# Gated causal short convolution followed by three-pattern relative-bias attention

A Trainium2 kernel in Tile, and a series of changes to it. Each change is traced through the code, then its result is given.

The first phase scales `x` by its norm gain, splits it into high and low float32r parts in `h`, and for 16 channel tiles computes four projections in three matmul products each, whose results pass through a three-tap causal convolution and a SiLU gate into `y32`. A second phase projects `y32` back, adds `x`, stores the sum in `x1d` and builds the split `h1` in the buffer that `y32` gave up. The third phase interleaves a list of projection thunks with attention steps for eight head pairs and three patterns, paced by estimated costs, and writes PE's instructions in a fixed order through `tc.manual_schedule`. Softmax uses the row maximum, carried as the minimum of negated scores, and the three patterns are merged when pattern 2 finishes. Tagged buffer pools bound how many tiles are live, and the framework derives waits from tile accesses.

## The inputs

The reference program's inputs, by name, type and shape:

~~~text
x: float32 [1, 1024, 1024]
conv_norm: float32 [1, 1024]
conv_w_in: float32 [1, 1024, 8192]
conv_w: float32 [1, 3, 2048]
conv_w_out: float32 [1, 2048, 1024]
attn_norm: float32 [1, 1024]
attn_w_in: float32 [1, 1024, 10240]
attn_q_gain: float32 [1, 3, 64]
attn_k_gain: float32 [1, 3, 64]
attn_w_out: float32 [1, 1024, 1024]
rel_bias: float32 [32, 48]
~~~

## The kernel

This version passes the check below.

~~~python
import math
from contextlib import ExitStack
import numpy as np
import concourse.bass as bass
import concourse.tile as tile
from concourse import mybir
from concourse._compat import with_exitstack
F32 = mybir.dt.float32
F32R = mybir.dt.float32r
I32 = mybir.dt.int32
AF = mybir.ActivationFunctionType
OP = mybir.AluOpType
AX = mybir.AxisListType
PSUM = bass.MemoryType.PSUM
DRAM = bass.MemoryType.DRAM
P = 128
D = 1024
S = 1024
KT = D // P
HALF = 512
E = 2048
NE = E // P
H = 16
HP = H // 2
G = 3
EPS = 1e-6
NEG = -1.0e30
@with_exitstack
def trunk(ctx: ExitStack, tc: tile.TileContext, a, out):
    nc = tc.nc
    consts = ctx.enter_context(tc.tile_pool(name="consts", bufs=1))
    dram = ctx.enter_context(tc.tile_pool(name="dram", bufs=1, space=DRAM))
    bigp = ctx.enter_context(tc.tile_pool(name="bigp", bufs=1))
    wp = ctx.enter_context(tc.tile_pool(name="wp", bufs=4))
    def const(name, shape):
        t = consts.tile(shape, F32, name=name)
        nc.gpsimd.dma_start(t, a[name])
        return t
    def load_w(src, n=1024):
        lo = wp.tile([P, 1024], F32R, name="wlo", tag="wlo", bufs=3)[:, :n]
        hi = wp.tile([P, 1024], F32R, name="whi", tag="whi", bufs=3)[:, :n]
        raw = wp.tile([P, 1024], F32, name="wraw", tag="wraw", bufs=2)[:, :n]
        nc.sync.dma_start(raw, src)
        nc.scalar.activation(hi, raw, AF.Copy)
        nc.vector.tensor_tensor(lo, raw, hi.bitcast(F32), op=OP.subtract)
        return hi, lo
    def rsqrt(pool, src, n, name, y=None):
        if y is None:
            y = pool.tile([P, n], F32, name=name, tag=name)
        t = pool.tile([P, n], F32, name=name + "t", tag=name + "t")
        nc.vector.tensor_scalar(y.bitcast(I32), src.bitcast(I32), -0.5, 1597463007.0, op0=OP.mult, op1=OP.add)
        for _ in range(3):
            nc.vector.tensor_tensor(t, y, y, op=OP.mult)
            nc.vector.scalar_tensor_tensor(t, t, -0.5, src, op0=OP.mult, op1=OP.mult)
            nc.vector.scalar_tensor_tensor(y, t, 1.5, y, op0=OP.add, op1=OP.mult)
        return y
    g1 = const("conv_norm", [P, KT])
    ident = const("ident", [P, P])
    ones = consts.tile([P, 1], F32, name="ones")
    nc.gpsimd.memset(ones, 1.0)
    ms2 = consts.tile([P, 24], F32, name="ms2")
    sqacc = consts.tile([P, S], F32, name="sqacc")
    def mean_square(pool, acc, ps, n, view):
        for j in range(n):
            nc.tensor.matmul(ps[:, j:j + 1], view(acc, j), ones, start=True, stop=True)
    bigs = ExitStack()
    big = bigs.enter_context(tc.tile_pool(name="big", bufs=1))
    h = big.tile([P, KT, 2, S], F32R, name="h", tag="big")
    y32 = bigp.tile([P, NE, S], F32, name="y32", tag="big")
    x1d = dram.tile([KT, P, S], F32, name="x1d")
    vecd = dram.tile([G, H, 512], F32, name="vecd")
    sk0 = dram.tile([H, P * 385], F32, name="sk0")
    sk1 = dram.tile([H, P * 385], F32, name="sk1")
    sk2 = dram.tile([H, P * 257], F32, name="sk2")
    szd = dram.tile([HP, P, S], F32, name="szd")
    yd = dram.tile([HP, P, S], F32, name="yd")
    od = dram.tile([HP, S, 2, 132], F32, name="od")
    with tc.tile_pool(name="rp", bufs=1) as rp, tc.tile_pool(name="cps", bufs=7, space=PSUM) as cps, \
            tc.tile_pool(name="cst", bufs=1, space=PSUM) as cst:
        R = rp.tile([P, S], F32, name="R")
        R2 = rp.tile([P, S], F32, name="R2")
        def load_x(hf):
            cs = slice(hf * HALF, hf * HALF + HALF)
            for kt in range(KT):
                xt = y32[:, 8 + kt, cs]
                nc.sync.dma_start(xt, a["x"][hf, kt])
                hi, lo = h[:, kt, 0, cs], h[:, kt, 1, cs]
                nc.scalar.activation(hi, xt, AF.Copy, scale=g1[:, kt:kt + 1])
                nc.vector.scalar_tensor_tensor(lo, xt, g1[:, kt:kt + 1], hi.bitcast(F32), op0=OP.mult,
                                               op1=OP.subtract)
                if kt == 0:
                    nc.scalar.activation(sqacc[:, cs], xt, AF.Square)
                else:
                    sq = cp.tile([P, HALF], F32, name="sq", tag="us")
                    nc.scalar.activation(sq, xt, AF.Square)
                    nc.gpsimd.tensor_tensor(sqacc[:, cs], sqacc[:, cs], sq, op=OP.add)
        def row_stats(hf):
            cs = slice(hf * HALF, hf * HALF + HALF)
            ps = cst.tile([P, HALF], F32, name="st", tag="st")
            mean_square(cp, sqacc, ps, 4, lambda t, j: t[:, hf * HALF + j * P:hf * HALF + (j + 1) * P])
            ms = cp.tile([P, 4], F32, name="ms", tag="ms")
            nc.vector.tensor_scalar(ms, ps[:, :4], 1.0 / D, EPS, op0=OP.mult, op1=OP.add)
            rt = rsqrt(cp, ms, 4, "rt")
            pb = cst.tile([P, HALF], F32, name="st", tag="st")
            for j in range(4):
                nc.tensor.transpose(pb[:, j * P:(j + 1) * P], rt[:, j:j + 1].to_broadcast([P, P]), ident)
            nc.scalar.activation(R[:, cs], pb, AF.Copy)
            nc.scalar.activation(R2[:, cs], R[:, cs], AF.Square)
        cw = const("conv_w", [P, NE, 3])
        g2 = const("attn_norm", [P, KT])
        def tables(vp, v):
            if v == 0:
                nc.gpsimd.dma_start(rel[:32], a["rel_bias"])
                nc.gpsimd.memset(rel[32:33], NEG)
            oh = vp.tile([33, 512], F32, name="oh", tag="oh", bufs=1)
            nc.gpsimd.dma_start(oh, a["onehot"][v])
            pv = cst.tile([P, HALF], F32, name="st", tag="st")
            nc.tensor.matmul(pv[:H], rel[:, v * H:(v + 1) * H], oh, start=True, stop=True)
            vs = vp.tile([H, 512], F32, name="vs", tag="vs", bufs=1)
            nc.scalar.activation(vs, pv[:H], AF.Copy)
            nc.gpsimd.dma_start(vecd[v], vs)
        def skew(v, h0):
            sk, w = ((sk0, 384), (sk1, 384), (sk2, 256))[v]
            nc.gpsimd.dma_start(sk[h0:h0 + 4].rearrange("h (i m) -> i h m", m=w + 1)[:, :, :w],
                                vecd[v, h0:h0 + 4][None, :, :w].to_broadcast([P, 4, w]))
        with tc.tile_pool(name="cp", bufs=2) as cp:
            rel = cp.tile([33, G * H], F32, name="rel", tag="rel", bufs=1)
            for e in range(NE):
                if e == 1:
                    for v in range(G):
                        tables(cp, v)
                elif 2 <= e < 14:
                    skew((e - 2) // 4, 4 * ((e - 2) % 4))
                vb = cp.tile([P, 2 + S], F32, name="vb", tag="vb")
                nc.gpsimd.memset(vb[:, 0:2], 0.0)
                us, sz, pB = {}, {}, {}
                W = {}
                def unit(k, hf):
                    evac(k, hf, products(k, hf))
                def products(k, hf):
                    cs = slice(hf * HALF, hf * HALF + HALF)
                    if k not in W:
                        W[k] = load_w(a["conv_w_in"][e, k])
                    whi, wlo = W[k]
                    ps = cps.tile([P, HALF], F32, name="pp", tag="pp")
                    for kt in range(KT):
                        ws = slice(kt * P, kt * P + P)
                        nc.tensor.matmul(ps, whi[:, ws], h[:, kt, 0, cs], start=(kt == 0), stop=False)
                        nc.tensor.matmul(ps, whi[:, ws], h[:, kt, 1, cs], start=False, stop=False)
                        nc.tensor.matmul(ps, wlo[:, ws], h[:, kt, 0, cs], start=False, stop=(kt == KT - 1))
                    return ps
                def evac(k, hf, ps):
                    cs = slice(hf * HALF, hf * HALF + HALF)
                    if k == 0:
                        us[hf] = cp.tile([P, HALF], F32, name="us", tag="us")
                        nc.vector.tensor_tensor(us[hf], ps, R2[:, cs], op=OP.mult)
                    elif k == 1:
                        nc.vector.tensor_tensor(vb[:, 2 + hf * HALF:2 + hf * HALF + HALF], ps, us[hf], op=OP.mult)
                    elif k == 2:
                        zs = cp.tile([P, HALF], F32, name="zs", tag="zs")
                        nc.vector.tensor_tensor(zs, ps, R[:, cs], op=OP.mult)
                        sz[hf] = cp.tile([P, HALF], F32, name="sz", tag="sz")
                        nc.scalar.activation(sz[hf], zs, AF.Silu)
                        nc.gpsimd.tensor_tensor(sz[hf], sz[hf], R[:, cs], op=OP.mult)
                    else:
                        t = cp.tile([P, HALF], F32, name="t", tag="t")
                        o = hf * HALF
                        nc.scalar.activation(t, vb[:, o:o + HALF], AF.Copy, scale=cw[:, e, 0:1])
                        nc.vector.scalar_tensor_tensor(t, vb[:, o + 1:o + 1 + HALF], cw[:, e, 1:2], t, op0=OP.mult,
                                                       op1=OP.add)
                        nc.vector.scalar_tensor_tensor(t, vb[:, o + 2:o + 2 + HALF], cw[:, e, 2:3], t, op0=OP.mult,
                                                       op1=OP.add)
                        nc.vector.tensor_tensor(t, ps, t, op=OP.mult)
                        nc.gpsimd.tensor_tensor(y32[:, e, cs], t, sz[hf], op=OP.mult)
                if e == 0:
                    for hf in range(2):
                        load_x(hf)
                        ps = {k: products(k, hf) for k in range(3)}
                        row_stats(hf)
                        for k in range(3):
                            evac(k, hf, ps[k])
                    unit(3, 0)
                    unit(3, 1)
                else:
                    for k in range(4):
                        for hf in range(2):
                            unit(k, hf)
    yhl = big.tile([P, NE, 2, HALF], F32R, name="yhl", tag="big")
    with tc.tile_pool(name="ops", bufs=7, space=PSUM) as ops, tc.tile_pool(name="op", bufs=3) as op, \
            tc.tile_pool(name="x1p", bufs=10) as x1p:
        x1t = {}
        h1 = None
        def split(hf):
            cs = slice(hf * HALF, hf * HALF + HALF)
            for kt in range(NE):
                hi, lo = yhl[:, kt, 0], yhl[:, kt, 1]
                nc.scalar.activation(hi, y32[:, kt, cs], AF.Copy)
                nc.vector.tensor_tensor(lo, y32[:, kt, cs], hi.bitcast(F32), op=OP.subtract)
        def make_h1(hf, dt):
            cs = slice(hf * HALF, hf * HALF + HALF)
            hi, lo = h1[:, dt, 0, cs], h1[:, dt, 1, cs]
            nc.scalar.activation(hi, x1t[hf, dt], AF.Copy, scale=g2[:, dt:dt + 1])
            nc.vector.scalar_tensor_tensor(lo, x1t[hf, dt], g2[:, dt:dt + 1], hi.bitcast(F32), op0=OP.mult,
                                           op1=OP.subtract)
        for hf in range(2):
            cs = slice(hf * HALF, hf * HALF + HALF)
            split(hf)
            if hf == 1:
                h1 = bigp.tile([P, KT, 2, S], F32R, name="h1", tag="big")
                for dt in range(KT):
                    make_h1(0, dt)
            for dt in range(KT):
                xt = op.tile([P, HALF], F32, name="xr", tag="xr")
                nc.gpsimd.dma_start(xt, a["x"][hf, dt])
                ps = ops.tile([P, HALF], F32, name="pp", tag="pp")
                for c in range(2):
                    whi, wlo = load_w(a["conv_w_out"][dt, c])
                    for k8 in range(8):
                        kt = c * 8 + k8
                        ws = slice(k8 * P, k8 * P + P)
                        nc.tensor.matmul(ps, whi[:, ws], yhl[:, kt, 0], start=(kt == 0), stop=False)
                        nc.tensor.matmul(ps, whi[:, ws], yhl[:, kt, 1], start=False, stop=False)
                        nc.tensor.matmul(ps, wlo[:, ws], yhl[:, kt, 0], start=False, stop=(kt == NE - 1))
                x1 = x1p.tile([P, HALF], F32, name="x1", tag="x1")
                x1t[hf, dt] = x1
                nc.vector.tensor_tensor(x1, ps, xt, op=OP.add)
                nc.gpsimd.dma_start(x1d[dt, :, cs], x1)
                if dt == 0:
                    nc.scalar.activation(sqacc[:, cs], x1, AF.Square)
                else:
                    sq = op.tile([P, HALF], F32, name="sq", tag="sq", bufs=2)
                    nc.scalar.activation(sq, x1, AF.Square)
                    nc.gpsimd.tensor_tensor(sqacc[:, cs], sqacc[:, cs], sq, op=OP.add)
                if hf == 1:
                    make_h1(1, dt)
    bigs.close()
    swap = const("swap", [P, P])
    gain = const("gain", [P, G, 2])
    nc.vector.tensor_scalar(gain[:, :, 0:1], gain[:, :, 0:1], 0.125, None, op0=OP.mult)
    rtok = consts.tile([P, 24], F32, name="rtok")
    er2 = consts.tile([P, 32], F32, name="er2")
    with tc.tile_pool(name="pp", bufs=3, space=PSUM) as pp, tc.tile_pool(name="sp", bufs=2, space=PSUM) as sp, \
            tc.tile_pool(name="ptp", bufs=1, space=PSUM) as ptp, tc.tile_pool(name="opp", bufs=2, space=PSUM) as opp, \
            tc.tile_pool(name="ap", bufs=2) as ap, tc.tile_pool(name="sm", bufs=2) as sm, \
            tc.manual_schedule(engines={mybir.EngineType.PE}):
        def temp(shape):
            t = ap.tile(shape, F32, name="tmp", tag="tmp", bufs=4)
            return t
        def raw_tile():
            t = ap.tile([P, HALF], F32, name="raw", tag="raw", bufs=4)
            return t
        def qk_tile(dt):
            t = ap.tile([P, S], dt, name="qk", tag="qk", bufs=10)
            return t
        R1 = sqacc
        def stats():
            ps = pp.tile([P, HALF], F32, name="pp", tag="pp")
            for g in range(G):
                mean_square(sm, sqacc, ps[:, 8 * g:], 8, lambda t, j: blk(t, g, j))
            nc.vector.tensor_scalar(ms2, ps[:, :24], 1.0 / D, EPS, op0=OP.mult, op1=OP.add)
            rsqrt(sm, ms2, 24, "rt", rtok)
        def spread():
            for hf in range(2):
                pb = pp.tile([P, HALF], F32, name="pp", tag="pp")
                for j in range(4):
                    b = hf * 4 + j
                    nc.tensor.transpose(pb[:, j * P:(j + 1) * P], rtok[:, b:b + 1].to_broadcast([P, P]), ident)
                nc.scalar.activation(R1[:, hf * HALF:(hf + 1) * HALF], pb, AF.Copy)
                pb2 = pp.tile([P, HALF], F32, name="pp", tag="pp")
                for j in range(4):
                    b = hf * 4 + j
                    nc.tensor.transpose(pb2[:, j * P:(j + 1) * P], ms2[:, b:b + 1].to_broadcast([P, P]), ident)
                mt = temp([P, HALF])
                nc.vector.transpose(mt.rearrange("p (c q) -> p c q", q=32), pb2.rearrange("p (c q) -> p c q", q=32))
                nc.vector.tensor_scalar(er2[:, hf * 16:(hf + 1) * 16],
                                        mt.rearrange("p (c q) -> p c q", q=32)[:, :, 0], EPS, None, op0=OP.mult)
        def blk(t, g, b):
            if g == 0:
                return t[:, b * P:(b + 1) * P]
            if g == 1:
                return t.rearrange("p (n s c) -> p c n s", n=2, c=4)[:, b // 2, b % 2]
            return t.rearrange("p (i r) -> p r i", r=8)[:, b]
        items = []
        marks = {}
        def item(load=None):
            it = {"load": load, "thunks": [], "w": None}
            items.append(it)
            return it
        def project(it, load, hfs, done):
            it = item(load) if it is None else it
            def kt_step(hf, kt):
                cs = slice(hf * HALF, hf * HALF + HALF)
                whi, wlo = it["w"]
                if kt == 0:
                    it["ps"] = pp.tile([P, HALF], F32, name="pp", tag="pp")
                ps = it["ps"]
                ws = slice(kt * P, kt * P + P)
                nc.tensor.matmul(ps, whi[:, ws], h1[:, kt, 0, cs], start=(kt == 0), stop=False)
                nc.tensor.matmul(ps, whi[:, ws], h1[:, kt, 1, cs], start=False, stop=False)
                nc.tensor.matmul(ps, wlo[:, ws], h1[:, kt, 0, cs], start=False, stop=(kt == KT - 1))
                if kt == KT - 1:
                    done(hf, ps)
            for hf in hfs:
                for kt in range(KT):
                    it["thunks"].append((0.645, lambda hf=hf, kt=kt: kt_step(hf, kt)))
        def proj_z(hp):
            def done(hf, ps):
                cs = slice(hf * HALF, hf * HALF + HALF)
                zs = temp([P, HALF])
                nc.vector.tensor_tensor(zs, ps, R1[:, cs], op=OP.mult)
                nc.scalar.activation(zs, zs, AF.Silu)
                nc.gpsimd.dma_start(szd[hp, :, cs], zs)
            project(None, lambda: load_w(a["wz"][hp]), (0, 1), done)
        QK = {}
        def proj_qk(hp, g):
            u = {}
            def done(which):
                def f(hf, ps):
                    if "st" not in u:
                        u["st"] = sm.tile([P, 2, 32], F32, name="st", tag="st")
                    raw = raw_tile()
                    u[which, hf] = raw
                    nc.scalar.activation(raw, ps, AF.Copy, scale=gain[:, g, which:which + 1])
                    sq = temp([P, HALF])
                    nc.scalar.activation(sq, ps, AF.Square)
                    nc.vector.tensor_reduce(out=u["st"][:, which, hf * 16:(hf + 1) * 16],
                                            in_=sq.rearrange("p (c q) -> p c q", q=32), op=OP.add, axis=AX.X,
                                            apply_transpose=True)
                return f
            for which in range(2):
                project(None, lambda which=which: load_w(a["wqk"][hp, g, which]), (0, 1), done(which))
            def norm():
                pst = pp.tile([P, HALF], F32, name="pp", tag="pp")
                nc.tensor.matmul(pst[:, :64], swap, u["st"].rearrange("p w c -> p (w c)"), start=True, stop=True)
                ag = sm.tile([P, 2, 32], F32, name="ag", tag="ag")
                nc.vector.scalar_tensor_tensor(ag, pst[:, :64].rearrange("p (w c) -> p w c", w=2), 1.0 / 64,
                                               er2[:, None, :].to_broadcast([P, 2, 32]), op0=OP.mult, op1=OP.add)
                u["ri"] = rsqrt(sm, ag.rearrange("p w c -> p (w c)"), 64, "ri")
                QK[hp, g] = [qk_tile(F32) for _ in range(2)] if g == 2 else [qk_tile(F32R) for _ in range(5)]
            def scale(which, hf):
                lo, up = slice(0, 64), slice(64, 128)
                t = QK[hp, g]
                cs = slice(hf * HALF, hf * HALF + HALF)
                raw = u[which, hf]
                rb = temp([P, HALF])
                nc.vector.transpose(rb.rearrange("p (c q) -> p c q", q=32),
                                    u["ri"][:, which * 32 + hf * 16:which * 32 + (hf + 1) * 16, None]
                                    .to_broadcast([P, 16, 32]))
                if g == 2:
                    nc.gpsimd.tensor_tensor(t[which][:, cs], raw, rb, op=OP.mult)
                    return
                q0, q1, ql, k0, k1 = t
                q0f, q1f, k0f, k1f = (x.bitcast(F32) for x in (q0, q1, k0, k1))
                nc.gpsimd.tensor_tensor(raw, raw, rb, op=OP.mult)
                if which == 0:
                    nc.scalar.activation(q0[lo, cs], raw[lo], AF.Copy)
                    nc.scalar.activation(q0[up, cs], raw[lo], AF.Copy)
                    nc.scalar.activation(q1[lo, cs], raw[up], AF.Copy)
                    nc.scalar.activation(q1[up, cs], raw[up], AF.Copy)
                    nc.vector.tensor_tensor(ql[lo, cs], raw[lo], q0f[lo, cs], op=OP.subtract)
                    nc.vector.tensor_tensor(ql[up, cs], raw[up], q1f[up, cs], op=OP.subtract)
                else:
                    nc.scalar.activation(k0[lo, cs], raw[lo], AF.Copy)
                    nc.scalar.activation(k1[up, cs], raw[up], AF.Copy)
                    nc.vector.tensor_tensor(k0[up, cs], raw[lo], k0f[lo, cs], op=OP.subtract)
                    nc.vector.tensor_tensor(k1[lo, cs], raw[up], k1f[up, cs], op=OP.subtract)
            return [norm] + [lambda w=w, hf=hf: scale(w, hf) for hf in range(2) for w in range(2)]
        VS = {}
        def proj_v(quad, g):
            it = item(lambda: (load_w(a["wv"][quad, g, 0]), load_w(a["wv"][quad, g, 1])))
            wide = {}
            def step(b, kt):
                if (quad, g) not in VS:
                    VS[quad, g] = ap.tile([P, 8, 256], F32, name="V", tag="V")
                V = VS[quad, g]
                if b % 2 == 0 and kt == 0:
                    wide["ps"] = pp.tile([P, 2, 256], F32, name="pp", tag="pp")
                ps = wide["ps"][:, b % 2]
                whi, wlo = it["w"][kt // 4]
                ws = slice((kt % 4) * 256, (kt % 4) * 256 + 256)
                hs, hl = blk(h1[:, kt, 0], g, b), blk(h1[:, kt, 1], g, b)
                nc.tensor.matmul(ps, hs, whi[:, ws], start=(kt == 0), stop=False)
                nc.tensor.matmul(ps, hs, wlo[:, ws], start=False, stop=False)
                nc.tensor.matmul(ps, hl, whi[:, ws], start=False, stop=(kt == KT - 1))
                if kt == KT - 1 and b % 2:
                    for j in (b - 1, b):
                        nc.scalar.activation(V[:, j], wide["ps"][:, j % 2], AF.Copy,
                                             scale=rtok[:, 8 * g + j:8 * g + j + 1])
            for b in range(8):
                for kt in range(KT):
                    it["thunks"].append((0.325, lambda b=b, kt=kt: step(b, kt)))
        flip = [0]
        def copy(dst, src):
            flip[0] += 1
            if flip[0] % 2:
                nc.vector.tensor_copy(dst, src)
            else:
                nc.scalar.activation(dst, src, AF.Copy)
        def attention(hp, g):
            u = {}
            quad = hp // 2
            lo, up = slice(0, 64), slice(64, 128)
            def begin():
                bt = []
                n = 128 if g == 2 else 256
                sk, w = ((sk0, 384), (sk1, 384), (sk2, 256))[g]
                for s in range(2):
                    b0 = ap.tile([P, 256], F32, name="bt", tag="bt", bufs=4)
                    nc.gpsimd.dma_start(b0[:, :n], sk[2 * hp + s, 127:127 + P * w]
                                        .rearrange("(i m) -> i m", m=w)[:, :n])
                    bt.append(b0)
                u["bt"] = bt
                if g == 2:
                    u["or"] = ap.tile([P, 8, 2, 132], F32, name="or", tag="or", bufs=1)
                    nc.gpsimd.dma_start(u["or"], od[hp].rearrange("(i r) g e -> i r g e", r=8))
                    u["sz"] = ap.tile([P, S], F32, name="sz", tag="sz")
                    nc.gpsimd.dma_start(u["sz"], szd[hp])
                u["nl"] = sm.tile([P, 8, 4], F32, name="nl", tag="nl", bufs=3)
            def nml(j, s):
                return u["nl"][:, j, s:s + 1], u["nl"][:, j, 2 + s:3 + s]
            def make(s, js, po_new, po_last, first):
                st = {}
                hs = lo if s == 0 else up
                def A():
                    if first:
                        begin()
                    t = QK[hp, g]
                    ps = sp.tile([P, 4, P], F32, name="ps", tag="ps")
                    xs = ap.tile([P, 4, P], F32, name="xs", tag="xs")
                    st["xs"] = xs
                    st["c"] = []
                    todo = []
                    for n, j in enumerate(js):
                        if g == 2:
                            nc.tensor.matmul(ps[:, n], blk(t[0], 2, j)[hs], blk(t[1], 2, j)[hs], start=True, stop=True)
                            x0, nk, vb = n, 1, [j]
                            bias = u["bt"][s][:, 0:128]
                        else:
                            alone = j == 0 if g == 0 else j % 2 == 0
                            x0, nk = 2 * n, 1 if alone else 2
                            vb = [j] if alone else [j - 1, j]
                            bias = u["bt"][s][:, 128:256] if alone else u["bt"][s]
                            ql, q, k = t[2], t[s], t[3 + s]
                            if g == 0:
                                kv = k[:, 0:256] if alone else k[:, (j - 1) * P:(j + 1) * P]
                            else:
                                kv = k.rearrange("p (m c) -> p c m", c=4)[:, j // 2]
                            out_ = ps[:, x0:x0 + 2]
                            nc.tensor.matmul(out_, blk(q, g, j), kv, start=True, stop=False)
                            nc.tensor.matmul(out_, blk(ql, g, j)[hs], kv[hs], start=False, stop=True)
                        st["c"] += [(x0 + i, j, vb[i], i == 0, i == nk - 1) for i in range(nk)]
                        todo.append((x0, nk, j, bias))
                    for x0, nk, j, bias in todo:
                        nm, L = nml(j, s)
                        x = xs[:, x0:x0 + nk].rearrange("p a b -> p (a b)")
                        nc.vector.tensor_tensor_reduce(out=x, in0=ps[:, x0:x0 + nk].rearrange("p a b -> p (a b)"),
                                                       in1=bias, op0=OP.add, op1=OP.min, scale=-1.0, scalar=3e38,
                                                       accum_out=nm)
                        nc.scalar.activation(x, x, AF.Exp, bias=nm, scale=-1.0, accum_out=L)
                def B():
                    pt = ptp.tile([P, 4, P], F32, name="pt", tag="pt")
                    n = len(st["c"])
                    for i, c in enumerate(st["c"]):
                        nc.tensor.transpose(pt[:, i], st["xs"][:, c[0]], ident)
                    pts = ap.tile([P, 4, P], F32, name="pts", tag="pts")
                    copy(pts[:, :n], pt[:, :n])
                    st["pts"] = pts
                def C():
                    if po_new:
                        u["po"] = opp.tile([P, 4, P], F32, name="po", tag="po")
                    po = u["po"]
                    V = VS[quad, g]
                    c0 = (hp % 2) * 128 + 64 * s
                    for i, (x, j, vb, f, l) in enumerate(st["c"]):
                        nc.tensor.matmul(po[:, j % 4, 64 * s:64 * s + 64], st["pts"][:, i], V[:, vb, c0:c0 + 64],
                                         start=f, stop=l)
                    if po_last:
                        finish(js[-1] // 4)
                return [A, B, C]
            def finish(q):
                if g < 2:
                    ow = ap.tile([P, 4, 132], F32, name="ow", tag="ow", bufs=1)
                    copy(ow[:, :, 0:128], u["po"])
                    nc.gpsimd.tensor_copy(ow[:, :, 128:132], u["nl"][:, 4 * q:4 * q + 4])
                    if g == 0:
                        nc.gpsimd.dma_start(od[hp, :, 0].rearrange("(b t) e -> t b e", b=8)[:, 4 * q:4 * q + 4], ow)
                    else:
                        for c in range(2):
                            nc.gpsimd.dma_start(od[hp, :, 1].rearrange("(n s c) e -> s c n e", n=2, c=4)[:, 2 * q + c],
                                                ow[:, 2 * c:2 * c + 2])
                    return
                r4 = slice(4 * q, 4 * q + 4)
                po, or_, nm, L = u["po"], u["or"], u["nl"][:, :, 0:2], u["nl"][:, :, 2:4]
                f = sm.tile([P, 4, 3, 2], F32, name="f", tag="f")
                den = sm.tile([P, 4, 3, 2], F32, name="den", tag="den")
                mx = sm.tile([P, 4, 1, 2], F32, name="mx", tag="mx")
                nc.vector.tensor_tensor(mx[:, :, 0], or_[:, r4, 0, 128:130], or_[:, r4, 1, 128:130], op=OP.min)
                nc.vector.tensor_tensor(mx[:, :, 0], mx[:, :, 0], nm[:, r4], op=OP.min)
                nc.vector.tensor_tensor(f[:, :, 0:2], mx.to_broadcast([P, 4, 2, 2]), or_[:, r4, :, 128:130],
                                        op=OP.subtract)
                nc.vector.tensor_tensor(f[:, :, 2], mx[:, :, 0], nm[:, r4], op=OP.subtract)
                nc.scalar.activation(f, f, AF.Exp)
                nc.vector.tensor_tensor(den[:, :, 0:2], f[:, :, 0:2], or_[:, r4, :, 130:132], op=OP.mult)
                nc.vector.tensor_tensor(den[:, :, 2], f[:, :, 2], L[:, r4], op=OP.mult)
                nc.vector.tensor_tensor(den[:, :, 0], den[:, :, 0], den[:, :, 1], op=OP.add)
                nc.vector.tensor_tensor(mx[:, :, 0], den[:, :, 0], den[:, :, 2], op=OP.add)
                nc.vector.reciprocal(mx, mx)
                nc.vector.tensor_tensor(f, f, mx.to_broadcast([P, 4, 3, 2]), op=OP.mult)
                oa, ob, oc = temp([P, 4, 2, 64]), temp([P, 4, 2, 64]), temp([P, 4, 2, 64])
                def weigh(eng, o, i, w):
                    eng.tensor_tensor(o, i, f[:, :, w, :, None].to_broadcast([P, 4, 2, 64]), op=OP.mult)
                weigh(nc.vector, oa, po.rearrange("p r (s e) -> p r s e", s=2), 2)
                weigh(nc.gpsimd, ob, or_[:, r4, 0, 0:128].rearrange("p r (s e) -> p r s e", s=2), 0)
                weigh(nc.gpsimd, oc, or_[:, r4, 1, 0:128].rearrange("p r (s e) -> p r s e", s=2), 1)
                nc.gpsimd.tensor_tensor(ob, ob, oc, op=OP.add)
                nc.vector.tensor_tensor(oa, oa, ob, op=OP.add)
                u["oa", q] = oa
            def D(q):
                pt = ptp.tile([P, 4, P], F32, name="pt", tag="pt")
                for rr in range(4):
                    nc.tensor.transpose(pt[:, rr], u["oa", q][:, rr].rearrange("p s e -> p (s e)"), ident)
                yv = u["sz"].rearrange("p (i r) -> p r i", r=8)[:, 4 * q:4 * q + 4]
                nc.vector.tensor_tensor(yv, pt, yv, op=OP.mult)
                if q == 1:
                    nc.gpsimd.dma_start(yd[hp], u["sz"])
            steps = []
            for q in range(2):
                for s in range(2):
                    for js in ([[4 * q, 4 * q + 1, 4 * q + 2, 4 * q + 3]] if g == 2 else
                               [[4 * q, 4 * q + 1], [4 * q + 2, 4 * q + 3]]):
                        first = not steps
                        po_new = s == 0 and js[0] == 4 * q
                        po_last = s == 1 and js[-1] == 4 * q + 3
                        steps.append(make(s, js, po_new, po_last, first))
                        if g == 2 and po_last:
                            steps[-1] += [lambda: None, lambda q=q: D(q)]
            return steps
        units = []
        for quad in range(4):
            for g in range(G):
                for hp in (2 * quad, 2 * quad + 1):
                    units.append((hp, g))
        def place(th, fs, gap):
            for i, f in enumerate(fs):
                th.insert((i + 1) * (gap - 1) + i, (0.15 if i == 0 else 0.0, f))
        pending = None
        for n, (hp, g) in enumerate(units):
            norm = proj_qk(hp, g)
            if pending is not None:
                place(items[pending[0]]["thunks"], pending[1], 4 if pending[2] else 8)
            pending = (len(items), norm, hp % 2 == 1)
            if hp % 2 == 0:
                proj_v(hp // 2, g)
            if n == 0:
                items[1]["thunks"].insert(4, (5.0, stats))
                items[1]["thunks"].append((2.0, spread))
                for i in range(HP):
                    proj_z(i)
            marks[hp, g] = len(items)
        y2 = {}
        def split_y(kt):
            if not y2:
                y2[-1] = bigp.tile([P, KT, 2, S], F32R, name="y2", tag="big")
            hl = y2[-1][:, kt]
            for hf in range(2):
                cs = slice(hf * HALF, hf * HALF + HALF)
                yt = raw_tile()
                nc.sync.dma_start(yt, yd[kt, :, cs])
                nc.scalar.activation(hl[:, 0, cs], yt, AF.Copy)
                nc.vector.tensor_tensor(hl[:, 1, cs], yt, hl[:, 0, cs].bitcast(F32), op=OP.subtract)
        part = {}
        def out1(dt):
            it = item(lambda: load_w(a["wo1"][dt], 768))
            def step(hf, kt):
                cs = slice(hf * HALF, hf * HALF + HALF)
                if dt == 0 and hf == 0 and kt == 0:
                    for i in range(6):
                        split_y(i)
                if hf == 0 and kt == 0:
                    part[dt] = qk_tile(F32)
                    nc.gpsimd.dma_start(part[dt], x1d[dt])
                whi, wlo = it["w"]
                if kt == 0:
                    it["ps"] = pp.tile([P, HALF], F32, name="pp", tag="pp")
                ps = it["ps"]
                ws = slice(kt * P, kt * P + P)
                hl = y2[-1][:, kt]
                nc.tensor.matmul(ps, whi[:, ws], hl[:, 0, cs], start=(kt == 0), stop=False)
                nc.tensor.matmul(ps, whi[:, ws], hl[:, 1, cs], start=False, stop=False)
                nc.tensor.matmul(ps, wlo[:, ws], hl[:, 0, cs], start=False, stop=(kt == 5))
                if kt == 5:
                    nc.vector.tensor_tensor(part[dt][:, cs], ps, part[dt][:, cs], op=OP.add)
            for hf in range(2):
                for kt in range(6):
                    it["thunks"].append((0.645, lambda hf=hf, kt=kt: step(hf, kt)))
        tail = len(items)
        for dt in range(KT):
            out1(dt)
        items[tail]["thunks"][:0] = [x for fn in pending[1] for x in ((1.5, lambda: None), (0.0, fn))]
        flat = []
        ends = {}
        for n, it in enumerate(items):
            if n == 0:
                flat.append((0, lambda it=it: it.update(w=it["load"]())))
            if n + 1 < len(items) and items[n + 1]["load"]:
                flat.append((0, lambda nx=items[n + 1]: nx.update(w=nx["load"]())))
            flat += it["thunks"]
            for k, v in marks.items():
                if v == n:
                    ends[k] = sum(c for c, _ in flat)
        pos = [0, 0.0]
        def fill(to):
            while pos[0] < len(flat) and pos[1] < to:
                c, f = flat[pos[0]]
                f()
                pos[0] += 1
                pos[1] += c
        LEAD = 14.0
        steps = []
        total = sum(c for c, _ in flat)
        for n, un in enumerate(units):
            st = attention(*un)
            t0 = ends[un] + LEAD
            t1 = ends[units[n + 1]] + LEAD if n + 1 < len(units) else t0 + 24.0
            for i, x in enumerate(st):
                steps.append((t0 + (t1 - t0) * i / len(st), (t1 - t0) / len(st), x))
        for k in range(len(steps) + 4):
            for lag in range(5):
                if 0 <= k - lag < len(steps) and lag < len(steps[k - lag][2]):
                    if k < len(steps):
                        fill(steps[k][0] + steps[k][1] * lag / 3)
                    with tc.high_priority(offset=400):
                        steps[k - lag][2][lag]()
        fill(1e9)
        split_y(6)
        split_y(7)
        w2 = [load_w(a["wo2"][i]) for i in range(2)]
        for dt in range(KT):
            ws = slice(dt * P, dt * P + P)
            for hf in range(2):
                cs = slice(hf * HALF, hf * HALF + HALF)
                ps = pp.tile([P, HALF], F32, name="pp", tag="pp")
                for i in range(2):
                    hl = y2[-1][:, 6 + i]
                    nc.tensor.matmul(ps, w2[i][0][:, ws], hl[:, 0, cs], start=(i == 0), stop=False)
                    nc.tensor.matmul(ps, w2[i][0][:, ws], hl[:, 1, cs], start=False, stop=False)
                    nc.tensor.matmul(ps, w2[i][1][:, ws], hl[:, 0, cs], start=False, stop=(i == 1))
                nc.vector.tensor_tensor(part[dt][:, cs], ps, part[dt][:, cs], op=OP.add)
                nc.sync.dma_start(out[dt, :, cs], part[dt][:, cs])
def t5_bucket(dist):
    d = np.maximum(dist, 1).astype(np.float32)
    large = 16 + (np.log(d / np.float32(16)) / np.float32(math.log(2048 / 16)) * np.float32(16)).astype(np.int32)
    return np.where(dist < 16, dist, np.minimum(large, 31))
def onehots():
    oh = np.zeros((G, 33, 512), np.float32)
    m = np.arange(512)
    n = 127 - m
    for v, (step, dil, ok) in enumerate([
            (255 - m, 1, m < 383),
            (255 - m, 4, m < 383),
            (n // 2, 16, (m < 255) & (n % 2 == 0))]):
        ok = ok & (step >= 0) & (step <= 128)
        row = np.where(ok, t5_bucket(np.clip(step, 0, 128) * dil), 32)
        oh[v, row, m] = 1.0
    return oh
def blocks(w, kt, n):
    k, c = w.shape
    return np.ascontiguousarray(w.reshape(k // (kt * P), kt, P, c // n, n).transpose(3, 0, 2, 1, 4)
                                .reshape(c // n, k // (kt * P), P, kt * n))
def kernel(x, conv_norm, conv_w_in, conv_w, conv_w_out, attn_norm, attn_w_in, attn_q_gain, attn_k_gain, attn_w_out,
           rel_bias):
    import concourse.bacc as bacc
    from concourse.bass_utils import run_bass_kernel_spmd
    f = np.ascontiguousarray
    xT = np.asarray(x)[0].T
    wi = np.asarray(conv_w_in)[0].reshape(D, 4, NE, P)
    aw = np.asarray(attn_w_in)[0]
    qkv = aw[:, :G * 3 * D].reshape(D, G, 3, D)
    sw = np.zeros((P, P), np.float32)
    for p in range(P):
        sw[p, (p // 64) * 64 + p % 32] = 1.0
        sw[p, (p // 64) * 64 + 32 + p % 32] = 1.0
    arrays = {
        "x": f(xT.reshape(KT, P, 2, HALF).transpose(2, 0, 1, 3)),
        "conv_norm": f(np.asarray(conv_norm)[0].reshape(KT, P).T),
        "attn_norm": f(np.asarray(attn_norm)[0].reshape(KT, P).T),
        "conv_w_in": f(wi[:, [2, 1, 3, 0]].reshape(KT, P, 4, NE, P).transpose(3, 2, 1, 0, 4).reshape(NE, 4, P, D)),
        "conv_w": f(np.asarray(conv_w)[0].reshape(3, NE, P).transpose(2, 1, 0)),
        "conv_w_out": blocks(np.asarray(conv_w_out)[0], 8, P),
        "wqk": f(qkv[:, :, 0:2].reshape(KT, P, G, 2, HP, P).transpose(4, 2, 3, 1, 0, 5).reshape(HP, G, 2, P, D)),
        "wv": f(qkv[:, :, 2].reshape(2, 4, P, G, 4, 256).transpose(4, 3, 0, 2, 1, 5).reshape(4, G, 2, P, D)),
        "wz": blocks(aw[:, G * 3 * D:], 8, P)[:, 0],
        "wo1": blocks(np.asarray(attn_w_out)[0, :768], 6, P)[:, 0],
        "wo2": f(np.asarray(attn_w_out)[0, 768:].reshape(2, P, D)),
        "gain": f(np.tile(np.stack([np.asarray(attn_q_gain)[0], np.asarray(attn_k_gain)[0]], 1), (1, 1, 2))
                  .transpose(2, 0, 1)),
        "rel_bias": f(np.asarray(rel_bias)),
        "onehot": onehots(),
        "ident": np.eye(P, dtype=np.float32),
        "swap": sw,
    }
    nc = bacc.Bacc("TRN2", target_bir_lowering=False, num_devices=1)
    args = {n: nc.dram_tensor(f"in_{n}", v.shape, mybir.dt.from_np(v.dtype), kind="ExternalInput").ap()
            for n, v in arrays.items()}
    o = nc.dram_tensor("out_x", (KT, P, S), F32, kind="ExternalOutput").ap()
    with tile.TileContext(nc) as tc:
        trunk(tc, args, o)
    r = run_bass_kernel_spmd(nc, [{f"in_{n}": v for n, v in arrays.items()}], core_ids=[0])
    return f(r.results[0]["out_x"].reshape(D, S).T).reshape(1, S, D)
~~~

## The check

Each version is built for the chip and then run in the instruction-level simulator with its race detector on. The run must end, and the outputs must be finite and agree with the reference within bounds. A version can fail by a data race (a PSUM bank conflict among them), a semaphore race, a deadlock, NaN or inf, wrong values, a read of memory that it has not written, or a refusal by the build. The simulator fills memory that was never written with NaN and refuses most reads of bytes that still belong to an earlier tile. Tile gives a tile its slot at its first write; tiles of one tag take their slots in the order in which the code first writes them, while other ready work may be reordered; a deadlock over slots is found when the kernel is built.

## Change 1, to the kernel above

~~~diff
--- before.py
+++ after.py
@@ -82,7 +82,7 @@
         def load_x(hf):
             cs = slice(hf * HALF, hf * HALF + HALF)
             for kt in range(KT):
-                xt = y32[:, 8 + kt, cs]
+                xt = cp.tile([P, HALF], F32, name="xt", tag="xt", bufs=8)
                 nc.sync.dma_start(xt, a["x"][hf, kt])
                 hi, lo = h[:, kt, 0, cs], h[:, kt, 1, cs]
                 nc.scalar.activation(hi, xt, AF.Copy, scale=g1[:, kt:kt + 1])
~~~

The change loads each piece of `x` into a tile of a new tag `xt` with eight buffers in `cp`, instead of into the upper half of `y32`. Two things are to be checked: whether the `cp` pool with these eight buffers fits in SBUF beside the other open pools, and whether every slice of `y32` is written by `evac` before `split` reads it.

Each `xt` is [128, 512] float32, 2 KiB per partition, so eight buffers are 16 KiB. In `cp`, `us`, `zs`, `sz` and `t` take two buffers of 2 KiB each, 16 KiB together. `oh` and `vs` add 4 KiB, and `vb` twice 4104 bytes. With `rel` and the small statistics tiles that is over 28 KiB, and with `xt` over 44 KiB.

Five SBUF pools are open around `cp`: `bigp` holds `y32` at 64 KiB, `big` holds `h` at 64 KiB, `wp` takes 12 + 12 + 8 = 32 KiB, `rp` takes 8 KiB, and `sqacc` alone is 4 KiB of `consts`. That is at least 172 KiB. The Trainium skill's page "SBUF — State Buffer" gives about 208 KiB usable per partition after the descriptor scratch. Less than 36 KiB is left for more than 44, so `cp` cannot be placed.

As for `y32`, `evac` with k = 3 writes `y32[:, e, cs]` for 16 values of `e` and both `hf`, which covers all that `split` reads. That place holds, but the build stops at the pool.

Verdict: the build refuses it.

Result: the version was refused by the build.

~~~text
ValueError: Not enough space for pool "cp" with 44.4375 kb per partition, max_allocated=0 in MemoryType.SB. There was 34.21875 kb per partition left
  Pool allocated at kernel.py:126
  line 707, in kernel: trunk(tc, args, o)
~~~

## Change 2, to the kernel above

~~~diff
--- before.py
+++ after.py
@@ -82,7 +82,7 @@
         def load_x(hf):
             cs = slice(hf * HALF, hf * HALF + HALF)
             for kt in range(KT):
-                xt = y32[:, 8 + kt, cs]
+                xt = cp.tile([P, HALF], F32, name="xt", tag="xt", bufs=8)
                 nc.sync.dma_start(xt, a["x"][hf, kt])
                 hi, lo = h[:, kt, 0, cs], h[:, kt, 1, cs]
                 nc.scalar.activation(hi, xt, AF.Copy, scale=g1[:, kt:kt + 1])
@@ -596,7 +596,8 @@
         tail = len(items)
         for dt in range(KT):
             out1(dt)
-        items[tail]["thunks"][:0] = [x for fn in pending[1] for x in ((1.5, lambda: None), (0.0, fn))]
+        place(items[tail]["thunks"], pending[1], 2)
+        items[tail]["thunks"].insert(0, (6.0, lambda: None))
         flat = []
         ends = {}
         for n, it in enumerate(items):
~~~

The change gives the pieces of `x` their own eight-buffer tag `xt` in `cp`, and interleaves the last unit's `norm` and `scale` thunks with the first `out1` item's steps behind a 6.0 filler. Two things are to be checked: whether `cp` with the added buffers fits in SBUF beside the other open pools, and whether `split_y` can obtain its `raw` slots in PE's written order.

`xt` adds eight buffers of 512 float32, 16 KiB per partition. `cp` already has 16 KiB in `us`, `zs`, `sz` and `t`, 4 KiB in `oh` and `vs`, and two `vb` of 4104 bytes, so it now needs over 44 KiB. Around it `bigp` and `big` hold 64 KiB each, `wp` 32, `rp` 8, and `sqacc` 4 in `consts`: 172 KiB or more. Of the roughly 208 KiB usable by the Trainium skill's page "SBUF — State Buffer", less than 36 remain. The pool `cp` is refused.

At the second place, `place` with gap 2 puts `step(0, 0)` ahead of `norm`. That step's `split_y(0)` needs a fifth `raw` tile while unit (7, 2) holds all four slots until its `scale` thunks run. They need the `swap` matmul of `norm`, which PE, kept in written order, reaches only after the matmul that waits for `split_y(0)`. This is a second fault, a circle over slots.

The pool is laid out while `trunk` is traced; scheduling, where the circle would show, is done on leaving the `TileContext`. The refusal of `cp` is met first.

Verdict: the build refuses it.

Result: the version was refused by the build.

~~~text
ValueError: Not enough space for pool "cp" with 44.4375 kb per partition, max_allocated=0 in MemoryType.SB. There was 34.21875 kb per partition left
  Pool allocated at kernel.py:126
  line 708, in kernel: trunk(tc, args, o)
~~~

## Change 3, to the kernel above

~~~diff
--- before.py
+++ after.py
@@ -333,7 +333,7 @@
                 pst = pp.tile([P, HALF], F32, name="pp", tag="pp")
                 nc.tensor.matmul(pst[:, :64], swap, u["st"].rearrange("p w c -> p (w c)"), start=True, stop=True)
                 ag = sm.tile([P, 2, 32], F32, name="ag", tag="ag")
-                nc.vector.scalar_tensor_tensor(ag, pst[:, :64].rearrange("p (w c) -> p w c", w=2), 1.0 / 64,
+                nc.vector.scalar_tensor_tensor(ag, pst[:, :64].rearrange("p (w c) -> p w c", w=2), 8.0 / 64,
                                                er2[:, None, :].to_broadcast([P, 2, 32]), op0=OP.mult, op1=OP.add)
                 u["ri"] = rsqrt(sm, ag.rearrange("p w c -> p (w c)"), 64, "ri")
                 QK[hp, g] = [qk_tile(F32) for _ in range(2)] if g == 2 else [qk_tile(F32R) for _ in range(5)]
@@ -351,7 +351,7 @@
                     return
                 q0, q1, ql, k0, k1 = t
                 q0f, q1f, k0f, k1f = (x.bitcast(F32) for x in (q0, q1, k0, k1))
-                nc.gpsimd.tensor_tensor(raw, raw, rb, op=OP.mult)
+                nc.vector.tensor_tensor(raw, raw, rb, op=OP.mult)
                 if which == 0:
                     nc.scalar.activation(q0[lo, cs], raw[lo], AF.Copy)
                     nc.scalar.activation(q0[up, cs], raw[lo], AF.Copy)
@@ -703,7 +703,7 @@
     args = {n: nc.dram_tensor(f"in_{n}", v.shape, mybir.dt.from_np(v.dtype), kind="ExternalInput").ap()
             for n, v in arrays.items()}
     o = nc.dram_tensor("out_x", (KT, P, S), F32, kind="ExternalOutput").ap()
-    with tile.TileContext(nc) as tc:
+    with tile.TileContext(nc, schedule_with_timeline_sim=True) as tc:
         trunk(tc, args, o)
     r = run_bass_kernel_spmd(nc, [{f"in_{n}": v for n, v in arrays.items()}], core_ids=[0])
     return f(r.results[0]["out_x"].reshape(D, S).T).reshape(1, S, D)
~~~

The change replaces the factor 1.0 / 64 by 8.0 / 64 in `norm`, moves the in-place product of `raw` and `rb` from GpSimd to the Vector engine, and turns on `schedule_with_timeline_sim`. Two things are to be checked: whether the copies and subtractions in `scale` read `raw` only after that product, and whether `ag` holds the mean square that `rsqrt` needs for each head.

In `scale`, ScalarE's copy in `done` has written `raw` and `nc.vector.transpose` has written `rb`; the product reads both and overwrites `raw` over the same elements. Its readers, ScalarE copies and Vector subtractions, are written after it on the same tile. The Trainium skill's page "VectorE: DVE Perf Modes" says that queue order alone does not make a same-engine read-after-write safe, but the framework's dependency tracking gives every reader its wait. Work may be reordered once it is ready, and a reader is not ready before the product that it waits for. This place holds.

For `ag`, `sq` squares the unscaled `ps`. The transposing `tensor_reduce` sums 32 channels per token, and each column of `swap` has two ones within one head, so `pst` holds the sum of 64 squares. The mean needs 1/64; 8.0 / 64 makes `ag` eight times the mean square, apart from `er2`, which carries `EPS`.

`rsqrt` then returns about 1/√8 of the right factor for both q and k, so each score shrinks to about 1/8, although `gain` already carries 0.125. The biases in `bt` are not shrunk, and `Exp` does not cancel a scale. The attention weights, and with them the outputs, are wrong.

Verdict: it gives wrong values.

Result: the version gave wrong values.

~~~text
output 0 (1, 1024, 1024): relative error 3.884e-01 (under 2e-2 is asked for); farthest at (0, 880, 603): -16.488487243652344 for -43.6895751953125
~~~
